# A change to a kernel

A Trainium2 kernel in raw Bass. Each change is traced through the code before it is run; then its result is given, and at the end why.

## The inputs

From the reference program:

~~~python
D_MODEL = 2048
BATCH = 1
SEQ = 256
DEPTH = 1
DEC_BATCH = 8
DEC_SEQ = 8
PAST_LEN = 256
PAGE_SIZE = 128
HEAD_DIM = 128
NSA_HEADS = 8
NSA_KV_HEADS = 2
NSA_GROUP = NSA_HEADS // NSA_KV_HEADS
CMP_LEN = 32
CMP_STRIDE = 16
SEL_BLOCK = 64
SEL_TOP_N = 16
WINDOW = 512
FORCE_BONUS = 1.0e4
MOBA_HEADS = 4
MOBA_BLOCK = 256
MOBA_TOP_K = 3
MEM_HEADS = 4
N_MEM = 256
NSA_Q_BLOCK = 64
MOBA_Q_BLOCK = 32
NSA_WIDTH = NSA_HEADS * HEAD_DIM
NSA_KV_WIDTH = NSA_KV_HEADS * HEAD_DIM
MOBA_WIDTH = MOBA_HEADS * HEAD_DIM
MEM_WIDTH = MEM_HEADS * HEAD_DIM
N_BRANCH = 3
IN_SPLITS = (NSA_WIDTH, 2 * NSA_KV_WIDTH, 2 * NSA_KV_WIDTH, 2 * NSA_KV_WIDTH, 3 * NSA_HEADS, NSA_WIDTH,
             MOBA_WIDTH, 2 * MOBA_WIDTH, MOBA_WIDTH, MEM_WIDTH, MEM_WIDTH, N_BRANCH * D_MODEL)
IN_WIDTH = sum(IN_SPLITS)
RMS_EPS = 1e-6
NEG_INF = -1e30
kernel_name = 'hybrid_nsa_moba_memory_step'
_drawn_inputs = setup_inputs
def setup_inputs(seed: int = 0) -> dict:
    key = jax.random.key(seed)
    ks = jax.random.split(key, 24)
    f32 = jnp.float32
    n_pages = PAST_LEN // PAGE_SIZE
    n_pool = (5 * DEC_BATCH * n_pages + 3) // 4
    win_rows = min(WINDOW, PAST_LEN)
    def nrm(k, shape, scale):
        return jax.random.normal(k, shape, f32) * scale
    page_table = jax.random.permutation(ks[0], n_pool)[:DEC_BATCH * n_pages].reshape(DEC_BATCH, n_pages).astype(jnp.int32)
    return {
        'x_prompt': nrm(ks[1], (BATCH, SEQ, D_MODEL), 1.0),
        'x_sample': nrm(ks[2], (DEC_BATCH, DEC_SEQ, D_MODEL), 1.0),
        'cache_cmp_kv': nrm(ks[3], (DEPTH, n_pool, PAGE_SIZE, 2, NSA_KV_HEADS, HEAD_DIM), 1.0),
        'cache_sel_kv': nrm(ks[4], (DEPTH, n_pool, PAGE_SIZE, 2, NSA_KV_HEADS, HEAD_DIM), 1.0),
        'cache_moba_kv': nrm(ks[5], (DEPTH, n_pool, PAGE_SIZE, 2, MOBA_HEADS, HEAD_DIM), 1.0),
        'cache_win_kv': nrm(ks[6], (DEPTH, DEC_BATCH, win_rows, 2, NSA_KV_HEADS, HEAD_DIM), 1.0),
        'cache_mem_kv': nrm(ks[7], (DEPTH, DEC_BATCH, N_MEM, 2, MEM_HEADS, HEAD_DIM), 1.0),
        'page_table': page_table,
        'mem_prompt': nrm(ks[8], (BATCH, N_MEM, D_MODEL), 1.0),
        'norm_g': 1.0 + nrm(ks[9], (DEPTH, D_MODEL), 0.1),
        'w_in': nrm(ks[10], (DEPTH, D_MODEL, IN_WIDTH), D_MODEL ** -0.5),
        'phi_pos': nrm(ks[11], (DEPTH, 2, CMP_LEN, HEAD_DIM), 0.1),
        'phi_w1': nrm(ks[12], (DEPTH, 2, CMP_LEN, HEAD_DIM, HEAD_DIM), (CMP_LEN * HEAD_DIM) ** -0.5),
        'phi_w2': nrm(ks[13], (DEPTH, 2, HEAD_DIM, HEAD_DIM), HEAD_DIM ** -0.5),
        'mem_norm_g': 1.0 + nrm(ks[14], (DEPTH, D_MODEL), 0.1),
        'w_mem_kv': nrm(ks[15], (DEPTH, D_MODEL, 2 * MEM_WIDTH), D_MODEL ** -0.5),
        'w_br_nsa': nrm(ks[16], (DEPTH, NSA_WIDTH, D_MODEL), NSA_WIDTH ** -0.5),
        'w_br_moba': nrm(ks[17], (DEPTH, MOBA_WIDTH, D_MODEL), MOBA_WIDTH ** -0.5),
        'w_br_mem': nrm(ks[18], (DEPTH, MEM_WIDTH, D_MODEL), MEM_WIDTH ** -0.5),
        'w_out': nrm(ks[19], (DEPTH, D_MODEL, D_MODEL), D_MODEL ** -0.5),
        'final_norm_g': 1.0 + nrm(ks[20], (D_MODEL,), 0.1),
    }
def setup_inputs(seed=0):
    import zlib
    import numpy as np
    out = dict(_drawn_inputs(seed))
    spreads = {}
    factors = {'phi_pos': 5.805}
    for name, (base, spread) in spreads.items():
        noise = np.random.default_rng([zlib.crc32(name.encode()), seed]).standard_normal(out[name].shape)
        drawn = base * np.exp(spread * noise) if base else spread * noise
        out[name] = jnp.asarray(drawn.astype(out[name].dtype))
    for name, factor in factors.items():
        out[name] = (out[name] * factor).astype(out[name].dtype)
    return out
~~~

## The kernel

This version passes the check below. Parts that the changes do not touch are left out, as marked.

~~~python
import numpy as np
import concourse.bass as bass
from concourse import mybir
from contextlib import ExitStack
P = 128
D_MODEL, SEQ, DEC_BATCH, DEC_SEQ, PAST, PAGE = 2048, 256, 8, 8, 256, 128
HD, NSA_H, GROUPS, MOBA_H, MEM_H, N_MEM = 128, 8, 2, 4, 4, 256
REP = NSA_H // GROUPS
CMP_LEN, CMP_STRIDE = 32, 16
N_CMP = SEQ // CMP_STRIDE - 1
EPS = 1e-6
NEG = -1e30
KB = D_MODEL // P
N_SMP = DEC_BATCH * DEC_SEQ
TOK = SEQ + N_SMP
HEADS = NSA_H + MOBA_H + MEM_H
PAGES = PAST // PAGE
KEYS_S = PAST + DEC_SEQ
SEQS = DEC_BATCH + 1
SCALE = HD ** -0.5
W_CMP, W_SEL, W_WIN, W_GN = 1024, 1536, 2048, 2560
W_ZN, W_QB, W_KB, W_ZB, W_QM, W_ZM, W_GM = 2584, 3608, 4120, 5144, 5656, 6168, 6680
NG = 3 * NSA_H
J_K, J_MEM, J_CMP, J_Q, J_PHI, J_V, J_Z, J_G0, J_MRG, J_OUT, J_END = 0, 4, 8, 10, 16, 20, 24, 32, 40, 64, 72
NGP = 32
# ... lines 26 to 28 left out
ALU = mybir.AluOpType
ACT = mybir.ActivationFunctionType
AX = mybir.AxisListType.X
class Chain:
    def __init__(self, eng, sem):
        self.eng, self.sem, self.n, self.reg, self.per, self.at = eng, sem, 0, None, 0, 0
    def loop(self, reg, per):
        self.reg, self.per, self.at = reg, per, 0
    def end(self, trips):
        assert self.at == self.per, ("chain", self.at, self.per)
        self.n += self.per * trips
        self.reg, self.at = None, 0
    def add(self, ins):
        self.at += 1
        ins.then_inc(self.sem, 1)
        return self.n + self.at if self.reg is None else self.reg * self.per + (self.n + self.at)
    def wait(self, mark):
        self.eng.wait_ge(self.sem, mark)
    def link(self, ins):
        self.wait(self.add(ins))
    def settle(self):
        self.n, self.at = self.n + self.at, 0
def build(nc, A):
    ctx = ExitStack()
    with ctx:
        def sem(name):
            return ctx.enter_context(nc.semaphore(name))
        BASE = 16512
        LIMIT = 229344
        ctx.enter_context(nc.sbuf_tensor("arena", [P, (LIMIT - BASE) // 4 - 64], f32))
        top = [BASE]
        def at(name, shape, dt, offset):
            size = 4 * int(np.prod(shape[1:]))
            assert offset % 32 == 0 and offset + size <= LIMIT - 64, (name, offset, size)
            return nc.alloc_sbuf_tensor_at(name, shape, dt, offset=offset)
        def fixed(name, shape, dt=f32):
            t = at(name, shape, dt, top[0])
            top[0] += -(-4 * int(np.prod(shape[1:])) // 32) * 32
            return t
        raw = fixed("raw", [P, 2, KB, P])
        w_hi = fixed("w_hi", [P, 2, KB, P], f32r)
        w_lo = fixed("w_lo", [P, 2, KB, P], f32r)
# ... lines 71 to 73 left out
        ones = fixed("ones", [P, P])
# ... lines 75 to 85 left out
        st = fixed("st", [P, 16])
# ... lines 87 to 94 left out
        F = top[0]
        Z_, O_, Q_, K_, V_, G_ = F, F + 20480, F + 40960, F + 61440, F + 81920, F + 94208
        x_t = at("x_t", [P, KB, TOK], f32, Z_)
        m_t = at("m_t", [P, KB, N_MEM], f32, Q_)
        m_lo = at("m_lo", [P, KB, N_MEM], f32r, Q_)
        m_hi = at("m_hi", [P, KB, N_MEM], f32r, O_)
# ... lines 101 to 103 left out
        m_ss = at("m_ss", [P, N_MEM], f32, V_ + 3840)
# ... lines 105 to 107 left out
        v_rows = at("v_rows", [P, 2, 12 * P], f32, V_)
        rt = at("rt", [P, 2, TOK], f32, V_)
        v_new = at("v_new", [P, 8, P], f32, G_)
        v_tmp = at("v_tmp", [P, 2, TOK], f32, G_ + 4608)
        inv_m = at("inv_m", [P, N_MEM], f32, G_ + 7168)
# ... lines 113 to 168 left out
        y_out = fixed("y_out", [P, KB, TOK])
        y_sq = fixed("y_sq", [P, 2, TOK])
        y_ss = fixed("y_ss", [P, TOK])
        bank = [ctx.enter_context(nc.psum_tensor(f"bank{n}", [P, 512], f32)) for n in range(8)]
        W, (S0, S1, S2, P0, P1, OB) = bank[:2], bank[2:]
        gate_dram = nc.dram_tensor("gate_scratch", [N_SMP, NG], f32, kind="Internal").ap()
        vnew_dram = nc.dram_tensor("vnew_scratch", [N_SMP, 8 * P], f32, kind="Internal").ap()
        def two(name):
            return [sem(f"{name}{u}") for u in range(2)]
        raw_ready, hi_ready, lo_ready, mm_done, w_free = [two(n) for n in ("raw_ready", "hi_ready", "lo_ready", "mm_done", "w_free")]
        v_out, g12_rdy = two("v_out"), two("g12_rdy")
        m_in, x_in, raw0_in, raw1_in = [[sem(f"{name}{n}") for n in range(4)] for name in ("m_in", "x_in", "raw0_in", "raw1_in")]
        (gains_in, ones_rdy, wg0_rdy, hi1_rdy, lo1_rdy, x_squared, m_squared, x_summed, m_summed, ss_done, rms_v, rms_r, hi_x, lo_x, hi_m, lo_m, gn_in, gn_rdy, gn_done, gn_copied,
         consts_in, g_turned, g_tanh, g_rows, pages_in, cmp_in, pos_in, own_cmp, hid_x, hid_e, hid_rdy, kc_done,
         kc_rdy, v_turned, v_rows_rdy, kv_out, gate_wr, gate_rd, vnew_wr, win_wr) = [sem(n) for n in (
             "gains_in ones_rdy wg0_rdy hi1_rdy lo1_rdy x_squared m_squared x_summed m_summed ss_done rms_v rms_r hi_x lo_x hi_m lo_m gn_in gn_rdy gn_done gn_copied "
             "consts_in g_turned g_tanh g_rows pages_in cmp_in pos_in own_cmp hid_x hid_e hid_rdy kc_done "
             "kc_rdy v_turned v_rows_rdy kv_out gate_wr gate_rd vnew_wr win_wr").split()]
        (s_ready, vc_rdy, max_rdy, exp_done, p_ready, pt_ready, pt_copied, o_ready, o_copied, z_rdy, z_tanh, z_done, g0_rdy,
         smp_saved, pt_win_copied) = [sem(n) for n in ("s_ready vc_rdy max_rdy exp_done p_ready pt_ready pt_copied o_ready "
                                        "o_copied z_rdy z_tanh z_done g0_rdy smp_saved pt_win_copied").split()]
        (b_staged, kt_in, vs_in, bs_ready, bvc_rdy, bmax_rdy, bexp_done, bp_ready, bpt_ready, bpt_copied, brow_ready,
         brow_copied, bo_ready, bo_copied, pad_zero, new_zero, pc_zero, pb_zero, bias_in) = [
            sem(n) for n in ("b_staged kt_in vs_in bs_ready bvc_rdy bmax_rdy bexp_done bp_ready bpt_ready bpt_copied "
                             "brow_ready brow_copied bo_ready bo_copied pad_zero new_zero pc_zero pb_zero bias_in").split()]
        (oz_rdy, oz_hi_rdy, oz_lo_rdy, mrg_rdy, mrg_hi_rdy, mrg_lo_rdy, y_in, y_sums, y_ssd, y_v, y_r, y_rdy, y_wr) = [
            sem(n) for n in ("oz_rdy oz_hi_rdy oz_lo_rdy mrg_rdy mrg_hi_rdy mrg_lo_rdy y_in y_sums y_ssd y_v y_r "
# ... lines 196 to 199 left out
        def one(t, idx, n=TOK, first=0):
            return t[:, bass.ds(idx, 1), first:first + n].rearrange("p a c -> p (a c)")
        def cross_rows(i, q):
            flat = p_x[:].rearrange("p q n -> p (q n)")
            if i >= MOBA_H:
                return p_x[:, q, :]
            return flat[:, P:3 * P] if q else flat[:, 0:P]
        @block.sync
        def _(sp):
            def weight_tile(u, j):
                sp.wait_ge(lo_ready[u], j + 1)
                sp.dma_start(raw[:, u, :, :].rearrange("p k c -> p (k c)"),
                             A["stream"][bass.ds(j * 2 + u, 1), :, :].rearrange("a p c -> p (a c)")
                             ).then_inc(raw_ready[u], 16)
            def weight_tiles(j0, j1):
                with sp.Fori(j0, j1) as j:
                    for u in range(2):
                        weight_tile(u, j)
            def memory_rows(n):
                sp.dma_start(m_t[:, 4 * n:4 * n + 4, :], A["m_t"][:, 4 * n:4 * n + 4, :]).then_inc(m_in[n], 16)
            def page_of(b, n):
                return sp.value_load(pages[0:1, b * PAGES + n:b * PAGES + n + 1], min_val=0, max_val=A["n_pool"] - 1)
            def compression_page(b, n):
                page = page_of(b, n)
                for c in range(2):
                    sp.dma_start(cmp_t[:, c, 2 * b:2 * b + 2, n * PAGE:(n + 1) * PAGE],
                                 A["cmp_pages"][bass.ds(page, 1), c, :, :, :].rearrange("a p g r -> p (a g) r")).then_inc(cmp_in, 16)
            for u in range(2):
                sp.sem_inc(raw_ready[u], 16)
            sp.dma_start(gains[:], A["gains"]).then_inc(gains_in, 16)
            for n in range(4):
                sp.dma_start(raw[:, 0, 4 * n:4 * n + 4, :].rearrange("p k c -> p (k c)"),
                             A["stream"][0, :, 4 * n * P:(4 * n + 4) * P]).then_inc(raw0_in[n], 16)
                sp.dma_start(x_t[:, 4 * n + 2:4 * n + 4, :], A["x_t"][:, 4 * n + 2:4 * n + 4, :]).then_inc(x_in[n], 16)
            sp.wait_ge(mm_done[0], 2)
            for u in range(2):
                weight_tile(u, 1)
# ... lines 237 to 249 left out
            def load_keys(b):
                for n in range(PAGES):
                    page = page_of(b, n)
                    sp.dma_start(kt_nsa[:, 0:2, n * PAGE:(n + 1) * PAGE],
                                 A["sel_k"][bass.ds(page, 1)].rearrange("a p g r -> p (a g) r")).then_inc(kt_in, 16)
                    sp.dma_start(kt_moba[:, :, n * PAGE:(n + 1) * PAGE],
                                 A["moba_k"][bass.ds(page, 1)].rearrange("a p g r -> p (a g) r")).then_inc(kt_in, 16)
                sp.dma_start(kt_nsa[:, 2:4, 0:PAST], A["win_k"][b]).then_inc(kt_in, 16)
                sp.dma_start(kt_mem[:], A["mem_k"][b]).then_inc(kt_in, 16)
            def load_values(b):
                for n in range(PAGES):
                    page = page_of(b, n)
                    sp.dma_start(vs_sel[:, n, :], A["sel_v"][bass.ds(page, 1)].rearrange("a p c -> p (a c)")).then_inc(vs_in, 16)
                    sp.dma_start(vs_moba[:, n, :], A["moba_v"][bass.ds(page, 1)].rearrange("a p c -> p (a c)")).then_inc(vs_in, 16)
                sp.dma_start(vs_win[:], A["win_v"][b].rearrange("n p c -> p n c")).then_inc(vs_in, 16)
                sp.dma_start(vs_mem[:], A["mem_v"][b].rearrange("n p c -> p n c")).then_inc(vs_in, 16)
                sp.dma_start(vs_new[0:DEC_SEQ, :], vnew_dram[b * DEC_SEQ:(b + 1) * DEC_SEQ, :]).then_inc(vs_in, 16)
# ... lines 267 to 370 left out
        def _(act):
            def split_hi(u, j):
                act.wait_ge(raw_ready[u], j * 16 + 16)
                act.wait_ge(mm_done[u], j + 1)
                nc.scalar.activation(w_hi[:, u], raw[:, u], ACT.Copy).then_inc(hi_ready[u], 1)
            act.sem_inc(v_rows_rdy, 2)
            for n in range(4):
# ... lines 378 to 381 left out
            def high_part(hi, x, gain, n, done):
                for kb in range(4 * n, 4 * n + 4):
                    nc.scalar.activation(hi[:, kb, :], x[:, kb, :], ACT.Identity, scale=gains[:, gain, kb:kb + 1]).then_inc(done, 1)
            def square(sq, x, n, done):
                nc.scalar.activation(sq[:, 4 * n:4 * n + 4], x[:, 4 * n:4 * n + 4], ACT.Square).then_inc(done, 1)
# ... lines 387 to 392 left out
            for n in range(4):
                act.wait_ge(raw1_in[n], 16)
                nc.scalar.activation(w_hi[:, 1, 4 * n:4 * n + 4], raw[:, 1, 4 * n:4 * n + 4], ACT.Copy).then_inc(hi1_rdy, 1)
            act.sem_inc(hi_ready[1], 1)
            for u in range(2):
# ... lines 398 to 411 left out
            act.wait_ge(rms_v, 1)
            nc.scalar.activation(inv[:], rt[:, 0, :], ACT.Sqrt).then_inc(rms_r, 1)
            high_part(m_hi, m_t, 1, 3, hi_m)
            for u in range(2):
                split_hi(u, 3)
            for u in range(2):
                split_hi(u, J_MEM)
            act.wait_ge(rms_v, 2)
            nc.scalar.activation(inv_m[:], rt[:, 0, 0:N_MEM], ACT.Sqrt).then_inc(rms_r, 1)
            act.wait_ge(g_turned, 1)
            nc.scalar.activation(gate_rows[:], P0[:, 0:384].rearrange("p (n c) -> p n c", c=P)[:, :, 0:NG],
                                 ACT.Tanh, scale=0.5).then_inc(g_tanh, 1)
            def turned_v(u, n, idx, m, new):
                act.wait_ge(v_turned, n + 1)
                tb = (P0, P1)[u]
                if new is not None:
                    nc.scalar.activation(v_new[64:P, bass.ds(new, 1), :].rearrange("p a c -> p (a c)"),
                                         tb[64:P, 256:384], ACT.Copy)
                nc.scalar.activation(v_rows[:, :, bass.ds(idx * P, P)],
                                     tb[:, 0:256].rearrange("p (n d) -> p n d", n=2), ACT.Copy).then_inc(v_rows_rdy, 1)
                if new is None:
                    act.dma_start(A["mem_out"][bass.ds(m + 4, 1)].rearrange("a p c -> p (a c)"), v_tmp[:, u, 0:N_MEM]).then_inc(v_out[u], 16)
                else:
                    act.dma_start(A["kv_out"][bass.ds(m + 12, 1)].rearrange("a p c -> p (a c)"), v_tmp[:, u, :]).then_inc(v_out[u], 16)
            with act.Fori(0, 2) as k:
                for u in range(2):
                    split_hi(u, k + (J_MEM + 1))
            with act.Fori(0, 2) as k:
                for u in range(2):
                    split_hi(u, k + (J_MEM + 3))
                for u in range(2):
                    turned_v(u, k * 2 + u, k * 2 + (8 + u), k * 2 + u, None)
            with act.Fori(0, J_PHI - J_CMP - 1) as k:
                for u in range(2):
                    split_hi(u, k + (J_CMP + 1))
            def hidden_tanh(c):
                act.wait_ge(hid_x, c + 1)
                nc.scalar.activation(he[:, c, 0:270], hx[:, c, 0:270], ACT.Tanh, scale=0.5).then_inc(hid_e, 1)
            for k in range(4):
                split_hi(0, J_PHI + k)
                if k == 2:
# ... lines 453 to 456 left out
            def value_pair(k):
                for u in range(2):
                    split_hi(u, k + (J_V + 1))
                for u in range(2):
                    turned_v(u, k * 2 + (4 + u), k * 2 + u, k * 2 + u, k * 2 + u)
            def softmax_rows(p, n, bias):
                nc.scalar.activation(p, p, ACT.Exp, bias=bias, accum_out=sums[:, n:n + 1]).then_inc(exp_done, 1)
# ... lines 464 to 478 left out
            def sample_exps(b):
                act.wait_ge(bmax_rdy, b * 3 + 1)
                nc.scalar.activation(pb_nsa[:, 0:KEYS_S], pb_nsa[:, 0:KEYS_S], ACT.Exp, bias=nmx[:, 0:1], accum_out=sums[:, 0:1]).then_inc(bexp_done, 1)
                nc.scalar.activation(pb_nsa[0:64, 288:288 + N_CMP], S0[0:64, 272:272 + N_CMP], ACT.Exp, bias=nmx[0:64, 1:2],
                                     accum_out=sums[0:64, 1:2]).then_inc(bexp_done, 1)
                act.wait_ge(bmax_rdy, b * 3 + 2)
                nc.scalar.activation(pb_moba[:, 0:KEYS_S], pb_moba[:, 0:KEYS_S], ACT.Exp, bias=nmx[:, 2:3], accum_out=sums[:, 2:3]).then_inc(bexp_done, 1)
                act.wait_ge(bmax_rdy, b * 3 + 3)
                nc.scalar.activation(pb_mem[:], S2[:, 0:N_MEM], ACT.Exp, bias=nmx[:, 3:4], accum_out=sums[:, 3:4]).then_inc(bexp_done, 1)
            def z_tanh_tile(u, i):
                split_hi(u, i + (J_Z + 1))
                act.wait_ge(z_rdy, i * 2 + u + 1)
                if i + u:
                    act.wait_ge(z_done, i * 2 + u)
                nc.scalar.activation(z_tmp[:], z_t[:, i * 2 + u, :], ACT.Tanh, scale=0.5).then_inc(z_tanh, 1)
            prompt_exps(0)
            value_pair(3)
# ... lines 496 to 509 left out
            def gate0_tile(u, b):
                split_hi(u, b + (J_G0 + 1))
                act.wait_ge(w_free[u], b + (J_G0 + 2))
                nc.scalar.activation(g0_t[:, b * 2 + u, :], g0_t[:, b * 2 + u, :], ACT.Tanh, scale=0.5).then_inc(g0_rdy, 1)
# ... lines 514 to 521 left out
            def oz_high(h0, h1):
                for h in range(h0, h1):
                    act.wait_ge(oz_rdy, h + 1)
                    nc.scalar.activation(oz_hi[:, h, :], oz[:, h % 2, :], ACT.Copy).then_inc(oz_hi_rdy, 1)
# ... lines 526 to 544 left out
        def _(dve):
            ch = Chain(dve, dve_chain)
            def split_lo(u, j):
                dve.wait_ge(hi_ready[u], j + 1)
                nc.vector.tensor_tensor(w_lo[:, u], raw[:, u], w_hi[:, u].bitcast(f32), ALU.subtract).then_inc(lo_ready[u], 1)
# ... lines 550 to 556 left out
            def root_input(n, total, v_sem):
                nc.vector.tensor_scalar(rt[:, 0, 0:n], total, 1.0 / D_MODEL, EPS, ALU.mult, ALU.add).then_inc(v_sem, 1)
            def inverse_root(n, out, r_sem, count):
                v, t, y = rt[:, 0, 0:n], rt[:, 1, 0:n], out[:, 0:n]
                dve.wait_ge(r_sem, count)
                ch.link(nc.vector.reciprocal(y, y))
                ch.link(nc.vector.tensor_tensor(t, y, y, ALU.mult))
                ch.link(nc.vector.tensor_tensor(t, t, v, ALU.mult))
                ch.link(nc.vector.tensor_scalar(t, t, -0.5, 1.5, ALU.mult, ALU.add))
                ch.link(nc.vector.tensor_tensor(y, y, t, ALU.mult))
            def low_part(lo, x, hi, gain, n, ready, done):
                for kb in range(4 * n, 4 * n + 4):
                    dve.wait_ge(ready, kb + 1)
                    nc.vector.scalar_tensor_tensor(lo[:, kb, :], x[:, kb, :], gains[:, gain, kb:kb + 1], hi[:, kb, :].bitcast(f32),
                                                   ALU.mult, ALU.subtract).then_inc(done, 1)
            def key_tile(n, bk, j):
                dve.wait_ge(mm_done[n % 2], j + 2)
                nc.vector.tensor_tensor(kv_t[:, 4 + n, :], bk[:, 0:TOK], inv[:], ALU.mult).then_inc(w_free[n % 2], 1)
            def gained(w, kbs, width):
                g = gains[:, 0, kbs].unsqueeze(2).to_broadcast([P, kbs.stop - kbs.start, width])
                return nc.vector.tensor_tensor(w, w, g, ALU.mult)
            def first_low(n):
                dve.wait_ge(hi1_rdy, n + 1)
                nc.vector.tensor_tensor(w_lo[:, 1, 4 * n:4 * n + 4], raw[:, 1, 4 * n:4 * n + 4], w_hi[:, 1, 4 * n:4 * n + 4].bitcast(f32),
                                        ALU.subtract).then_inc(lo1_rdy, 1)
            def add_quarter(sq, n, squared, summed):
                dve.wait_ge(squared, n + 1)
                nc.vector.tensor_tensor(sq[:, 0:4], sq[:, 0:4], sq[:, 4 * n:4 * n + 4], ALU.add).then_inc(summed, 1)
                dve.wait_ge(summed, n)
            def add_last(sq, total, summed):
                nc.vector.tensor_tensor(sq[:, 0:2], sq[:, 0:2], sq[:, 2:4], ALU.add).then_inc(summed, 1)
                dve.wait_ge(summed, 4)
                nc.vector.tensor_tensor(total, sq[:, 0, :], sq[:, 1, :], ALU.add).then_inc(summed, 1)
            dve.wait_ge(gains_in, 16)
            for n in range(4):
# ... lines 592 to 596 left out
            dve.wait_ge(gn_in, 32)
            gained(w_gn[:], slice(0, KB), NGP).then_inc(gn_rdy, 1)
            low_part(h_lo, x_t, h_hi, 0, 2, hi_x, lo_x)
            first_low(0)
# ... lines 601 to 623 left out
            dve.wait_ge(gn_done, 1)
            nc.vector.tensor_tensor(v_tmp[:, 0, :], P0[:, 0:TOK], inv[:], ALU.mult).then_inc(gn_copied, 1)
            split_lo(0, 3)
            key_tile(4, key_banks[4], 2)
            for n in range(1, 4):
                add_quarter(m_sq, n, m_squared, m_summed)
            split_lo(1, 3)
            key_tile(5, key_banks[5], 2)
            add_last(m_sq, m_ss[:], m_summed)
            for u in range(2):
                split_lo(u, J_MEM)
                key_tile(6 + u, W[u], 3)
            dve.wait_ge(ss_done, 2)
            root_input(N_MEM, P1[:, 0:N_MEM], rms_v)
            inverse_root(N_MEM, inv_m, rms_r, 2)
            ch.settle()
            dve.wait_ge(g_tanh, 1)
            nc.vector.tensor_scalar(gate_rows[:], gate_rows[:], 0.5, 0.5, ALU.mult, ALU.add).then_inc(g_rows, 1)
            dve.wait_ge(g_rows, 1)
            dve.wait_ge(consts_in, 6 * 16)
            gc = gate_rows[:, 0:2, :].rearrange("p q (h k) -> p q h k", k=3)[:, :, :, 0]
            nc.vector.tensor_tensor(gc, gc, vis_cmp[:], ALU.mult).then_inc(g_rows, 1)
            for k in range(2):
                for u in range(2):
                    dve.wait_ge(mm_done[u], J_MEM + 2 + k)
                    nc.vector.tensor_tensor(kv_t[:, 12 + 2 * k + u, 0:N_MEM], ((S0, S1), W)[k][u][:, 0:N_MEM], inv_m[:], ALU.mult).then_inc(w_free[u], 1)
                    split_lo(u, J_MEM + 1 + k)
            def value_tile(u, j, m, n, scale):
                dve.wait_ge(mm_done[u], j + 2)
                dve.wait_ge(v_out[u], m * 16 + 16)
                nc.vector.tensor_tensor(v_tmp[:, u, 0:n], W[u][:, 0:n], scale[:, 0:n], ALU.mult).then_inc(w_free[u], 1)
                split_lo(u, j + 1)
            with dve.Fori(0, 2) as k:
                for u in range(2):
                    value_tile(u, k + (J_MEM + 2), k, N_MEM, inv_m)
            for k in range(2):
                for u in range(2):
                    dve.wait_ge(mm_done[u], J_CMP + k + 2)
                    ch.link(nc.vector.tensor_tensor(kv_t[:, 2 * k + u, :], W[u][:, 0:TOK], inv[:], ALU.mult))
                    dve.sem_inc(w_free[u], 1)
                    rows = kv_t[:, 2 * k + u, 0:SEQ].rearrange("p (g n s) -> p g s n", g=PAGES, s=CMP_STRIDE)
                    nc.vector.tensor_copy(cmp_t[:, k, 2 * DEC_BATCH + u, :].rearrange("p (g s n) -> p g s n", g=PAGES, s=CMP_STRIDE),
                                          rows).then_inc(own_cmp, 1)
                    split_lo(u, J_CMP + k + 1)
            ch.settle()
            def query_tile(u, j, slot):
                dve.wait_ge(mm_done[u], j + 2)
                nc.vector.scalar_tensor_tensor(slot, W[u][:, 0:TOK], SCALE, inv[:], ALU.mult, ALU.mult).then_inc(w_free[u], 1)
                split_lo(u, j + 1)
            with dve.Fori(0, J_PHI - J_Q - 1) as k:
                for u in range(2):
                    query_tile(u, k + J_Q, one(q_t, k * 2 + u))
            query_tile(0, J_PHI - 1, q_t[:, 10, :])
            dve.wait_ge(mm_done[1], J_PHI + 1)
            nc.vector.scalar_tensor_tensor(q_t[:, 11, :], W[1][:, 0:TOK], SCALE, inv[:], ALU.mult, ALU.mult).then_inc(w_free[1], 1)
            def hidden_in(c):
                bk = (S0, S1)[c]
                ch.link(nc.vector.tensor_copy(st[:, c:c + 1], bk[:, 289:290]))
                nc.vector.tensor_scalar_add(hx[:, c, 0:270].rearrange("p (q n) -> p q n", n=N_CMP),
                                            bk[:, 1:289].rearrange("p (q n) -> p q n", n=CMP_STRIDE)[:, :, 0:N_CMP],
                                            st[:, c:c + 1]).then_inc(hid_x, 1)
            def hidden_out(c):
                dve.wait_ge(hid_e, c + 1)
                ch.link(nc.vector.tensor_scalar(he[:, c, 0:270], he[:, c, 0:270], 0.5, 0.5, ALU.mult, ALU.add))
                nc.vector.tensor_tensor(hid[:, c, :], hx[:, c, 0:270], he[:, c, 0:270], ALU.mult).then_inc(hid_rdy, 1)
            for k in range(4):
                query_tile(0, J_PHI + k, q_t[:, 12 + k, :])
                dve.wait_ge(mm_done[1], J_PHI + k + 2)
                dve.sem_inc(hi_ready[1], 1)
                dve.sem_inc(lo_ready[1], 1)
# ... lines 694 to 698 left out
            dve.wait_ge(kc_done, 1)
            nc.vector.tensor_copy(kc[:].rearrange("p s n -> p (s n)"), S2[:, 0:270]).then_inc(kc_rdy, 1)
            def prompt_softmax(i):
                slope = slopes[:, i:i + 1]
# ... lines 703 to 730 left out
                def scale_p(p, n, q, br):
                    return nc.vector.tensor_scalar(p, p, rsc[:, n:n + 1], gate_rows[:, q, i * 3 + br:i * 3 + br + 1],
                                                   ALU.mult, ALU.mult)
# ... lines 734 to 782 left out
            def z_scaled(u, i):
                dve.wait_ge(mm_done[u], i + (J_Z + 2))
                ch.link(nc.vector.tensor_tensor(z_t[:, i * 2 + u, :], W[u][:, 0:TOK], inv[:], ALU.mult))
                dve.sem_inc(w_free[u], 1)
                dve.sem_inc(z_rdy, 1)
                split_lo(u, i + (J_Z + 1))
            def z_gated(u, i):
                slot = z_t[:, i * 2 + u, :]
                dve.wait_ge(z_tanh, i * 2 + (u + 1))
                nc.vector.scalar_tensor_tensor(slot, z_tmp[:], 1.0, slot, ALU.add, ALU.mult).then_inc(z_done, 1)
# ... lines 793 to 811 left out
            def gate0_scaled(u, b):
                dve.wait_ge(mm_done[u], b + (J_G0 + 2))
                nc.vector.tensor_tensor(g0_t[:, b * 2 + u, :], W[u][:, 0:TOK], inv[:], ALU.mult).then_inc(w_free[u], 1)
# ... lines 815 to 830 left out
            def oz_split(h0, h1):
                for h in range(h0, h1, 2):
                    for u in range(2):
                        if h:
                            dve.wait_ge(oz_lo_rdy, h + u - 1)
                        nc.vector.scalar_tensor_tensor(oz[:, u, :], o_t[:, h + u, :], 0.5, z_t[:, h + u, :], ALU.mult,
                                                       ALU.mult).then_inc(oz_rdy, 1)
                    for u in range(2):
                        dve.wait_ge(oz_hi_rdy, h + u + 1)
                        nc.vector.tensor_tensor(oz_lo[:, h + u, :], oz[:, u, :], oz_hi[:, h + u, :].bitcast(f32),
                                                ALU.subtract).then_inc(oz_lo_rdy, 1)
# ... lines 842 to 887 left out
        def _(pe):
            for u in range(2):
                pe.sem_inc(mm_done[u], 1)
            def part(u, j, hi, lo, n, kbs, out=None, first=0, last=KB - 1, spare=False):
                if kbs[0] == 0:
                    pe.wait_ge(lo_ready[u], j + 2)
                    if not spare:
                        pe.wait_ge(w_free[u], j + 1)
                out = W[u] if out is None else out
                for kb in kbs:
                    nc.tensor.matmul(out[:, 0:n], w_hi[:, u, kb, :], hi[:, kb, :], start=(kb == first), stop=False)
                    nc.tensor.matmul(out[:, 0:n], w_hi[:, u, kb, :], lo[:, kb, :], start=False, stop=False)
                    mm = nc.tensor.matmul(out[:, 0:n], w_lo[:, u, kb, :], hi[:, kb, :], start=False, stop=(kb == last))
                if kbs[-1] == KB - 1:
                    mm.then_inc(mm_done[u], 1)
            ALL, PART_A, PART_B, PART_C = range(KB), range(0, 5), range(5, 10), range(10, KB)
            def turn_value(u, n, blocks):
                pe.wait_ge(v_rows_rdy, n + 1)
                for m, first in enumerate((0, P, TOK - P)[:blocks]):
                    mm = nc.tensor.transpose((P0, P1)[u][:, m * P:(m + 1) * P], v_tmp[:, u, first:first + P], ident[:])
                mm.then_inc(v_turned, 1)
            pe.wait_ge(ones_rdy, 1)
            for n in range(16):
                nc.tensor.matmul(P1[:, 0:P], ones[:], ones[:], start=True, stop=True)
            for kb in range(KB):
                if kb % 4 == 0:
                    pe.wait_ge(x_in[kb // 4], 32)
                    pe.wait_ge(wg0_rdy, kb // 4 + 1)
                mm = nc.tensor.matmul(W[0][:, 0:TOK], raw[:, 0, kb, :], x_t[:, kb, :], start=(kb == 0), stop=(kb == KB - 1))
            mm.then_inc(mm_done[0], 1)
            pe.wait_ge(gn_rdy, 1)
            for m in range(4):
# ... lines 920 to 923 left out
            for kb in range(KB):
                if kb % 4 == 0:
                    pe.wait_ge(lo1_rdy, kb // 4 + 1)
                pe.wait_ge(lo_x, kb + 1)
                nc.tensor.matmul(W[1][:, 0:TOK], w_hi[:, 1, kb, :], h_hi[:, kb, :], start=(kb == 0), stop=False)
                nc.tensor.matmul(W[1][:, 0:TOK], w_hi[:, 1, kb, :], h_lo[:, kb, :], start=False, stop=False)
                mm = nc.tensor.matmul(W[1][:, 0:TOK], w_lo[:, 1, kb, :], h_hi[:, kb, :], start=False, stop=(kb == KB - 1))
            mm.then_inc(mm_done[1], 1)
            part(0, 1, h_hi, h_lo, TOK, ALL, S0, spare=True)
            part(1, 1, h_hi, h_lo, TOK, ALL, S1, spare=True)
            pe.wait_ge(x_summed, 5)
            nc.tensor.matmul(P1[:, 0:TOK], ones[:], x_ss[:], start=True, stop=True).then_inc(ss_done, 1)
            part(0, 2, h_hi, h_lo, TOK, ALL, S2, spare=True)
            part(1, 2, h_hi, h_lo, TOK, ALL, OB, spare=True)
            for u in range(2):
                pe.wait_ge(w_free[u], 2)
                part(u, 3, h_hi, h_lo, TOK, ALL, spare=True)
            pe.wait_ge(m_summed, 5)
            pe.wait_ge(rms_v, 1)
            nc.tensor.matmul(P1[:, 0:N_MEM], ones[:], m_ss[:], start=True, stop=True).then_inc(ss_done, 1)
            pe.wait_ge(gn_copied, 1)
            for m, first in enumerate((0, P, TOK - P)):
                mm = nc.tensor.matmul(P0[:, m * P:m * P + NGP], v_tmp[:, 0, first:first + P], fold[:], start=True, stop=True)
            mm.then_inc(g_turned, 1)
            pe.wait_ge(lo_m, KB)
            for u in range(2):
                pe.wait_ge(w_free[u], 3)
                part(u, J_MEM, m_hi, m_lo, N_MEM, ALL, (S0, S1)[u], spare=True)
            for u in range(2):
                pe.wait_ge(w_free[u], 5)
                part(u, J_MEM + 1, m_hi, m_lo, N_MEM, ALL, spare=True)
            pe.wait_ge(consts_in, 6 * 16)
            pe.wait_ge(g_tanh, 1)
            with pe.Fori(0, 2) as k:
                for u in range(2):
                    part(u, k + (J_MEM + 2), m_hi, m_lo, N_MEM, ALL)
                for u in range(2):
                    pe.wait_ge(w_free[u], k + (J_MEM + 4))
                    turn_value(u, k * 2 + u, 2)
            for j in range(J_CMP, J_CMP + 2):
                for u in range(2):
                    part(u, j, h_hi, h_lo, TOK, ALL)
            with pe.Fori(0, J_PHI - J_Q) as k:
                for u in range(2):
                    part(u, k + J_Q, h_hi, h_lo, TOK, ALL)
            pe.wait_ge(cmp_in, 16 * PAGES * 2 * DEC_BATCH)
            pe.wait_ge(pos_in, 16)
            pe.wait_ge(own_cmp, 4)
            blocks = cmp_t[:].rearrange("p c q (g s n) -> p c s q g n", g=PAGES, s=CMP_STRIDE)
            width = (2 * SEQS + 1) * CMP_STRIDE
            for k in range(4):
# ... lines 975 to 978 left out
                for s in range(CMP_STRIDE):
                    mm = nc.tensor.matmul(out, raw[:, 1, s, :], blocks[:, c, s], start=(m + s == 0),
                                          stop=(m == 1 and s == CMP_STRIDE - 1), skip_group_check=True)
                mm.then_inc(mm_done[1], 1)
            pe.wait_ge(hid_rdy, 1)
            nc.tensor.matmul(S2[:, 0:270], w_phi2[:, 0, :], hid[:, 0, :], start=True, stop=True).then_inc(kc_done, 1)
            def value_pair(k):
                for u in range(2):
                    part(u, k + J_V, h_hi, h_lo, TOK, ALL)
                for u in range(2):
                    pe.wait_ge(w_free[u], k + (J_V + 2))
                    turn_value(u, k * 2 + (u + 4), 3)
            def prompt_scores(i):
# ... lines 992 to 1073 left out
            def sample_turn(b):
                for n, (bk, p) in enumerate(((P0, pb_nsa), (P1, pb_moba), (S2, pb_mem))):
                    pe.wait_ge(bp_ready, b * 3 + (n + 1))
                    for m in range(3 if n < 2 else 2):
                        mm = nc.tensor.transpose(bk[:, m * P:(m + 1) * P], p[:, m * P:(m + 1) * P], ident[:])
                    mm.then_inc(bpt_ready, 1)
# ... lines 1080 to 1107 left out
            def sample_columns(b):
                pe.wait_ge(brow_copied, b + 1)
                pe.wait_ge(bo_copied, b)
                nc.tensor.matmul(OB[:, 384:448], o_rows[:, 0, :], pick_nsa[:], start=True, stop=True)
                nc.tensor.matmul(OB[:, 448:480], o_rows[:, 1, :], pick_x[:], start=True, stop=True)
                nc.tensor.matmul(OB[:, 480:512], o_rows[:, 2, :], pick_x[:], start=True, stop=True).then_inc(bo_ready, 1)
# ... lines 1114 to 1162 left out
            pe.wait_ge(y_sums, 2 * KB + 1)
            nc.tensor.matmul(S0[:, 0:TOK], ones[:], y_ss[:], start=True, stop=True).then_inc(y_ssd, 1)
def kernel(**inputs):
    import concourse.bacc as bacc
    from concourse.bass_utils import run_bass_kernel_spmd
    a = {k: np.asarray(v) for k, v in inputs.items()}
    n_pool = a["cache_sel_kv"].shape[1]
    def tiles(m, c0, n):
        return m[:, c0:c0 + n * P].reshape(KB, P, n, P).transpose(2, 1, 0, 3).reshape(n, P, KB * P)
    w_in = a["w_in"][0]
    w_br = np.concatenate([a["w_br_nsa"][0], a["w_br_moba"][0], a["w_br_mem"][0]], 0)
    sel, win, mob = tiles(w_in, W_SEL, 4), tiles(w_in, W_WIN, 4), tiles(w_in, W_KB, 8)
    g = tiles(w_in, W_GM, 48)
    br = tiles(w_br, 0, KB)
    merge = [x for k in range(KB // 2) for x in (g[16 + 2 * k:18 + 2 * k], g[32 + 2 * k:34 + 2 * k], br[2 * k:2 * k + 2])]
    w_q = np.concatenate([tiles(w_in, 0, 8), tiles(w_in, W_QB, 4), tiles(w_in, W_QM, 4)], 0)
    phi = a["phi_w1"][0].reshape(2, 2, CMP_STRIDE, HD, HD).transpose(0, 1, 3, 2, 4).reshape(4, P, KB * P)
    stream = np.concatenate([
        sel[:2], win[:2], mob[:4], tiles(a["w_mem_kv"][0], 0, 8), tiles(w_in, W_CMP, 4), w_q[:12],
        np.stack([w_q[12:], phi], 1).reshape(8, P, KB * P), sel[2:], win[2:], mob[4:],
        tiles(w_in, W_ZN, 8), tiles(w_in, W_ZB, 4), tiles(w_in, W_ZM, 4), g[:16], *merge, tiles(a["w_out"][0], 0, KB)], 0)
    assert stream.shape[0] == 2 * J_END
    def blocks_t(x):
        return x.reshape(-1, KB, P).transpose(2, 1, 0)
    def keys_t(x):
        return x.transpose(0, 3, 2, 1)
    q, s = np.arange(SEQ)[:, None], np.arange(SEQ)[None, :]
    dist = np.where(s <= q, s - q, NEG).astype(np.float32)
# ... lines 1191 to 1198 left out
    slopes = np.tile(np.concatenate([s_nsa, s_moba, np.zeros(4)]).astype(np.float32), (P, 1))
    t, s = np.arange(DEC_SEQ)[:, None] + PAST, np.arange(KEYS_S)[None, :]
    d_smp = np.where(s <= t, s - t, NEG)
    bias_nsa = np.tile((s_nsa[:, None, None] * d_smp).reshape(64, KEYS_S), (2, 1)).astype(np.float32)
# ... lines 1203 to 1211 left out
    host = {
        "w_gn": w_gn, "fold": np.tile(np.eye(NGP, dtype=np.float32), (P // NGP, 1)),
# ... lines 1214 to 1223 left out
        "moba_k": keys_t(moba_c[:, :, 0]), "moba_v": moba_c[:, :, 1].reshape(n_pool, PAGE, -1),
        "win_k": keys_t(win_c[:, :, 0]), "win_v": win_c[:, :, 1].reshape(DEC_BATCH, 2, P, -1),
        "mem_k": keys_t(mem_c[:, :, 0]), "mem_v": mem_c[:, :, 1].reshape(DEC_BATCH, 2, P, -1),
        "cache_win": win_c.reshape(DEC_BATCH, PAST, -1),
        "dist": dist, "mask_cmp": mask_cmp, "vis_cmp": vis, "slopes": slopes,
        "pick_nsa": np.tile(np.eye(64, dtype=np.float32), (2, 1)),
        "pick_x": np.kron(np.eye(4), np.eye(32, DEC_SEQ)).astype(np.float32),
        "bias_nsa": bias_nsa, "bias_moba": bias_moba.reshape(P, KEYS_S), "ident": np.eye(P, dtype=np.float32),
    }
    out_shapes = {"y_out": (KB, P, TOK), "kv_out": (20, P, TOK), "mem_out": (8, P, N_MEM), "win_old": (DEC_BATCH, PAST, 4 * HD)}
    nc = bacc.Bacc("TRN2", target_bir_lowering=False, num_devices=1)
    A, arrays = {"n_pool": n_pool}, {}
    for name, v in host.items():
        arrays["in_" + name] = np.ascontiguousarray(v)
        A[name] = nc.dram_tensor("in_" + name, v.shape, mybir.dt.from_np(v.dtype), kind="ExternalInput").ap()
    for name, shape in out_shapes.items():
        A[name] = nc.dram_tensor("out_" + name, shape, f32, kind="ExternalOutput").ap()
    build(nc, A)
    res = run_bass_kernel_spmd(nc, [arrays], core_ids=[0]).results[0]
    y = res["out_y_out"].reshape(D_MODEL, TOK).T
    kv = res["out_kv_out"].transpose(2, 0, 1)
    mem = res["out_mem_out"].transpose(2, 0, 1)
    def pick(ks, vs):
        both = np.stack([kv[:, ks], kv[:, vs]], 1)
        return both[:SEQ][None, None], both[SEQ:].reshape(1, DEC_BATCH, DEC_SEQ, 2, -1, HD)
    cmp_p, cmp_s = pick([0, 1], [2, 3])
    sel_p, sel_s = pick([4, 5], [12, 13])
    win_p, win_s = pick([6, 7], [14, 15])
    mob_p, mob_s = pick([8, 9, 10, 11], [16, 17, 18, 19])
    win_all = np.concatenate([res["out_win_old"].reshape(1, DEC_BATCH, PAST, 2, GROUPS, HD), win_s], 2)
    out = (y[:SEQ].reshape(1, SEQ, D_MODEL), y[SEQ:].reshape(DEC_BATCH, DEC_SEQ, D_MODEL),
           cmp_p, sel_p, mob_p, win_p, np.stack([mem[:, :4], mem[:, 4:]], 1)[None, None],
           cmp_s, sel_s, mob_s, win_all)
    return tuple(np.ascontiguousarray(v) for v in out)
~~~

## The check

Each version is built for the chip and then run in the instruction-level simulator with its race detector on. The run must end, and the outputs must be finite and agree with the reference within bounds. A version can fail by a data race, a semaphore race, a deadlock, NaN or inf, wrong values, a read of memory that it has not written, or a refusal by the build. The simulator fills memory that was never written with NaN and refuses most reads of bytes that still belong to an earlier tile.

## Change 1, to the kernel above

~~~diff
--- before.py
+++ after.py
@@ -180,10 +180,10 @@
         m_in, x_in, raw0_in, raw1_in = [[sem(f"{name}{n}") for n in range(4)] for name in ("m_in", "x_in", "raw0_in", "raw1_in")]
         (gains_in, ones_rdy, wg0_rdy, hi1_rdy, lo1_rdy, x_squared, m_squared, x_summed, m_summed, ss_done, rms_v, rms_r, hi_x, lo_x, hi_m, lo_m, gn_in, gn_rdy, gn_done, gn_copied,
          consts_in, g_turned, g_tanh, g_rows, pages_in, cmp_in, pos_in, own_cmp, hid_x, hid_e, hid_rdy, kc_done,
-         kc_rdy, v_turned, v_rows_rdy, kv_out, gate_wr, gate_rd, vnew_wr, win_wr) = [sem(n) for n in (
+         kc_rdy, im_v, im_r, im_rdy, v_turned, v_rows_rdy, kv_out, gate_wr, gate_rd, vnew_wr, win_wr) = [sem(n) for n in (
              "gains_in ones_rdy wg0_rdy hi1_rdy lo1_rdy x_squared m_squared x_summed m_summed ss_done rms_v rms_r hi_x lo_x hi_m lo_m gn_in gn_rdy gn_done gn_copied "
              "consts_in g_turned g_tanh g_rows pages_in cmp_in pos_in own_cmp hid_x hid_e hid_rdy kc_done "
-             "kc_rdy v_turned v_rows_rdy kv_out gate_wr gate_rd vnew_wr win_wr").split()]
+             "kc_rdy im_v im_r im_rdy v_turned v_rows_rdy kv_out gate_wr gate_rd vnew_wr win_wr").split()]
         (s_ready, vc_rdy, max_rdy, exp_done, p_ready, pt_ready, pt_copied, o_ready, o_copied, z_rdy, z_tanh, z_done, g0_rdy,
          smp_saved, pt_win_copied) = [sem(n) for n in ("s_ready vc_rdy max_rdy exp_done p_ready pt_ready pt_copied o_ready "
                                         "o_copied z_rdy z_tanh z_done g0_rdy smp_saved pt_win_copied").split()]
@@ -418,29 +418,34 @@
                 split_hi(u, J_MEM)
             act.wait_ge(rms_v, 2)
             nc.scalar.activation(inv_m[:], rt[:, 0, 0:N_MEM], ACT.Sqrt).then_inc(rms_r, 1)
+            act.wait_ge(im_v, 1)
+            nc.scalar.activation(st[:, 10:12], st[:, 8:10], ACT.Sqrt).then_inc(im_r, 1)
             act.wait_ge(g_turned, 1)
             nc.scalar.activation(gate_rows[:], P0[:, 0:384].rearrange("p (n c) -> p n c", c=P)[:, :, 0:NG],
                                  ACT.Tanh, scale=0.5).then_inc(g_tanh, 1)
             def turned_v(u, n, idx, m, new):
                 act.wait_ge(v_turned, n + 1)
                 tb = (P0, P1)[u]
-                if new is not None:
-                    nc.scalar.activation(v_new[64:P, bass.ds(new, 1), :].rearrange("p a c -> p (a c)"),
-                                         tb[64:P, 256:384], ACT.Copy)
+                nc.scalar.activation(v_new[64:P, bass.ds(new, 1), :].rearrange("p a c -> p (a c)"),
+                                     tb[64:P, 256:384], ACT.Copy)
                 nc.scalar.activation(v_rows[:, :, bass.ds(idx * P, P)],
                                      tb[:, 0:256].rearrange("p (n d) -> p n d", n=2), ACT.Copy).then_inc(v_rows_rdy, 1)
-                if new is None:
-                    act.dma_start(A["mem_out"][bass.ds(m + 4, 1)].rearrange("a p c -> p (a c)"), v_tmp[:, u, 0:N_MEM]).then_inc(v_out[u], 16)
-                else:
-                    act.dma_start(A["kv_out"][bass.ds(m + 12, 1)].rearrange("a p c -> p (a c)"), v_tmp[:, u, :]).then_inc(v_out[u], 16)
+                act.dma_start(A["kv_out"][bass.ds(m + 12, 1)].rearrange("a p c -> p (a c)"), v_tmp[:, u, :]).then_inc(v_out[u], 16)
             with act.Fori(0, 2) as k:
                 for u in range(2):
                     split_hi(u, k + (J_MEM + 1))
             with act.Fori(0, 2) as k:
                 for u in range(2):
                     split_hi(u, k + (J_MEM + 3))
-                for u in range(2):
-                    turned_v(u, k * 2 + u, k * 2 + (8 + u), k * 2 + u, None)
+            act.wait_ge(im_rdy, 1)
+            for n in range(2):
+                act.wait_ge(mm_done[n], J_MEM + 5)
+            for n in range(2):
+                nc.scalar.activation(v_rows[:, n, 8 * P:12 * P], (S2, OB)[n][:], ACT.Copy, scale=st[:, 10 + n:11 + n]).then_inc(v_rows_rdy, 2)
+            act.wait_ge(v_rows_rdy, 2 + 4)
+            for n in range(2):
+                act.dma_start(A["memv_out"][n * P:(n + 1) * P], v_rows[:, n, 8 * P:12 * P]).then_inc(v_out[n], 16)
+                act.sem_inc(v_out[n], 16)
             with act.Fori(0, J_PHI - J_CMP - 1) as k:
                 for u in range(2):
                     split_hi(u, k + (J_CMP + 1))
@@ -635,7 +640,15 @@
                 key_tile(6 + u, W[u], 3)
             dve.wait_ge(ss_done, 2)
             root_input(N_MEM, P1[:, 0:N_MEM], rms_v)
+            nc.vector.tensor_scalar(st[:, 8:10], P1[:, N_MEM:N_MEM + 2], 1.0 / D_MODEL, EPS, ALU.mult, ALU.add).then_inc(im_v, 1)
             inverse_root(N_MEM, inv_m, rms_r, 2)
+            v, y, t = st[:, 8:10], st[:, 10:12], st[:, 12:14]
+            dve.wait_ge(im_v, 1)
+            dve.wait_ge(im_r, 1)
+            ch.link(nc.vector.reciprocal(y, y))
+            ch.link(nc.vector.scalar_tensor_tensor(t, y, -0.5, y, ALU.mult, ALU.mult))
+            ch.link(nc.vector.tensor_tensor(t, t, v, ALU.mult))
+            nc.vector.scalar_tensor_tensor(y, t, 1.5, y, ALU.add, ALU.mult).then_inc(im_rdy, 1)
             ch.settle()
             dve.wait_ge(g_tanh, 1)
             nc.vector.tensor_scalar(gate_rows[:], gate_rows[:], 0.5, 0.5, ALU.mult, ALU.add).then_inc(g_rows, 1)
@@ -655,7 +668,8 @@
                 split_lo(u, j + 1)
             with dve.Fori(0, 2) as k:
                 for u in range(2):
-                    value_tile(u, k + (J_MEM + 2), k, N_MEM, inv_m)
+                    dve.sem_inc(w_free[u], 1)
+                    split_lo(u, k + (J_MEM + 3))
             for k in range(2):
                 for u in range(2):
                     dve.wait_ge(mm_done[u], J_CMP + k + 2)
@@ -940,6 +954,8 @@
                 part(u, 3, h_hi, h_lo, TOK, ALL, spare=True)
             pe.wait_ge(m_summed, 5)
             pe.wait_ge(rms_v, 1)
+            for n in range(2):
+                nc.tensor.matmul(P1[:, N_MEM + n:N_MEM + n + 1], m_ss[:, n * P:(n + 1) * P], ones[:, 0:1], start=True, stop=True)
             nc.tensor.matmul(P1[:, 0:N_MEM], ones[:], m_ss[:], start=True, stop=True).then_inc(ss_done, 1)
             pe.wait_ge(gn_copied, 1)
             for m, first in enumerate((0, P, TOK - P)):
@@ -954,12 +970,20 @@
                 part(u, J_MEM + 1, m_hi, m_lo, N_MEM, ALL, spare=True)
             pe.wait_ge(consts_in, 6 * 16)
             pe.wait_ge(g_tanh, 1)
-            with pe.Fori(0, 2) as k:
-                for u in range(2):
-                    part(u, k + (J_MEM + 2), m_hi, m_lo, N_MEM, ALL)
-                for u in range(2):
-                    pe.wait_ge(w_free[u], k + (J_MEM + 4))
-                    turn_value(u, k * 2 + u, 2)
+            for u in range(2):
+                pe.wait_ge(w_free[u], 4)
+            for t in range(4):
+                u, j = t % 2, J_MEM + 2 + t // 2
+                pe.wait_ge(lo_ready[u], j + 2)
+                for i in range(4):
+                    kb = 4 * t + i
+                    high, low = (w[:, u, 4 * i:4 * i + 4, :].rearrange("p k c -> p (k c)") for w in (w_hi, w_lo))
+                    for n in range(2):
+                        out, rows = (S2, OB)[n], slice(n * P, (n + 1) * P)
+                        nc.tensor.matmul(out[:], m_hi[:, kb, rows], high, start=(kb == 0), stop=False)
+                        nc.tensor.matmul(out[:], m_lo[:, kb, rows], high, start=False, stop=False)
+                        mm = nc.tensor.matmul(out[:], m_hi[:, kb, rows], low, start=False, stop=(kb == KB - 1))
+                mm.then_inc(mm_done[u], 1)
             for j in range(J_CMP, J_CMP + 2):
                 for u in range(2):
                     part(u, j, h_hi, h_lo, TOK, ALL)
@@ -1178,7 +1202,8 @@
     w_q = np.concatenate([tiles(w_in, 0, 8), tiles(w_in, W_QB, 4), tiles(w_in, W_QM, 4)], 0)
     phi = a["phi_w1"][0].reshape(2, 2, CMP_STRIDE, HD, HD).transpose(0, 1, 3, 2, 4).reshape(4, P, KB * P)
     stream = np.concatenate([
-        sel[:2], win[:2], mob[:4], tiles(a["w_mem_kv"][0], 0, 8), tiles(w_in, W_CMP, 4), w_q[:12],
+        sel[:2], win[:2], mob[:4], tiles(a["w_mem_kv"][0], 0, 4),
+        a["w_mem_kv"][0][:, 512:].reshape(4, 4, P, 512).transpose(0, 2, 1, 3).reshape(4, P, KB * P), tiles(w_in, W_CMP, 4), w_q[:12],
         np.stack([w_q[12:], phi], 1).reshape(8, P, KB * P), sel[2:], win[2:], mob[4:],
         tiles(w_in, W_ZN, 8), tiles(w_in, W_ZB, 4), tiles(w_in, W_ZM, 4), g[:16], *merge, tiles(a["w_out"][0], 0, KB)], 0)
     assert stream.shape[0] == 2 * J_END
@@ -1230,7 +1255,7 @@
         "pick_x": np.kron(np.eye(4), np.eye(32, DEC_SEQ)).astype(np.float32),
         "bias_nsa": bias_nsa, "bias_moba": bias_moba.reshape(P, KEYS_S), "ident": np.eye(P, dtype=np.float32),
     }
-    out_shapes = {"y_out": (KB, P, TOK), "kv_out": (20, P, TOK), "mem_out": (8, P, N_MEM), "win_old": (DEC_BATCH, PAST, 4 * HD)}
+    out_shapes = {"y_out": (KB, P, TOK), "kv_out": (20, P, TOK), "mem_out": (4, P, N_MEM), "memv_out": (N_MEM, 4 * P), "win_old": (DEC_BATCH, PAST, 4 * HD)}
     nc = bacc.Bacc("TRN2", target_bir_lowering=False, num_devices=1)
     A, arrays = {"n_pool": n_pool}, {}
     for name, v in host.items():
@@ -1252,6 +1277,6 @@
     mob_p, mob_s = pick([8, 9, 10, 11], [16, 17, 18, 19])
     win_all = np.concatenate([res["out_win_old"].reshape(1, DEC_BATCH, PAST, 2, GROUPS, HD), win_s], 2)
     out = (y[:SEQ].reshape(1, SEQ, D_MODEL), y[SEQ:].reshape(DEC_BATCH, DEC_SEQ, D_MODEL),
-           cmp_p, sel_p, mob_p, win_p, np.stack([mem[:, :4], mem[:, 4:]], 1)[None, None],
+           cmp_p, sel_p, mob_p, win_p, np.stack([mem, res["out_memv_out"].reshape(N_MEM, MEM_H, HD)], 1)[None, None],
            cmp_s, sel_s, mob_s, win_all)
     return tuple(np.ascontiguousarray(v) for v in out)
~~~

### Trace

1. The diff, hunk by hunk.
 - Semaphores: adds `im_v`, `im_r`, `im_rdy`.
 - ScalarE: adds a Sqrt from `st[:, 8:10]` to `st[:, 10:12]`. `turned_v` loses its memory branch. Its four memory calls give way to two scaled copies from S2 and OB into `v_rows[:, n, 1024:1536]` and two DMAs to `memv_out`.
 - VectorE: adds the root input and one Newton step on `st` columns 8 to 13. The memory `value_tile` calls become `sem_inc(w_free)` plus `split_lo`.
 - TensorE: adds two one-column matmuls into P1 columns 256 and 257. Memory `part` and `turn_value` calls become a loop over t into S2 and OB.
 - Host: repacks stream tiles 12 to 15, shrinks `mem_out` to 4, adds `memv_out`.

2. Name lists. Both the tuple and the string gain the three names after `kc_rdy` and before `v_turned`. The order matches, so no semaphore is swapped.

3. Added sums in P1. Is the bank free? `pe.wait_ge(rms_v, 1)` follows the read of the x sums, and `pe.wait_ge(m_summed, 5)` covers `m_ss`. Each new matmul has K=128, M=128, N=1, start and stop both set. The following `P1[:, 0:N_MEM]` matmul with start set clears written bits over the bank but not data, as the Trainium skill's PSUM page states, and nothing accumulates there. Its `ss_done` increment comes last, and matmuls complete in program order, so `dve.wait_ge(ss_done, 2)` covers columns 256 and 257 too.

4. The small root. VectorE writes `st[:, 8:10]` with `im_v`; ScalarE waits `im_v` 1 and writes `st[:, 10:12]` with `im_r`; VectorE waits both. Reciprocal gives y = 1/sqrt(v); t = -0.5·y·y; t = t·v; y = (t+1.5)·y. That is a right Newton step. Each dependent pair is linked through the chain, and `im_rdy` carries the last write to ScalarE. ScalarE takes `rms_v` 2, then `im_v` 1, and VectorE issues both before its first wait on `rms_r` 2, so no cycle forms.

5. Weight splits for tiles 6 and 7. Could `w_lo` be overwritten while tile 6 is read, now that the wait on `mm_done` in `value_tile` is gone? `split_lo(u, 7)` waits `hi_ready[u]` 8. That increment comes from `split_hi(u, 7)`, which waits `mm_done[u]` 8. `mm_done` starts at 1, so 8 means tile 6 has finished. At k=1, `split_lo(u, 8)` needs `hi_ready` 9, behind `mm_done` 9, tile 7. The order is kept transitively.

6. The new matmul loop. t=0: u=0, j=6, waits `lo_ready[0]` 8, kb 0 to 3. t=1: u=1, j=6, kb 4 to 7. t=3: u=1, j=7, waits `lo_ready[1]` 9, kb 12 to 15, stop at kb 15. `mm_done[0]` and `mm_done[1]` both reach 9, which is `J_MEM + 5`, the value ScalarE awaits before reading S2 and OB. The output is 512 fp32 columns, one bank exactly. The moving operand `high` is 4·128 = 512 contiguous columns, and the stationary is 128 by 128.

7. Are S2 and OB free before t=0? They last held key tiles from `part(0, 2, ...)` and `part(1, 2, ...)`. `key_tile(4)` and `key_tile(5)` come before `key_tile(6 + u)`, each adding one to `w_free`. The loop waits `w_free[u]` 4, and the earlier `part` at `J_MEM + 1` already waited 5. `key_banks` is defined in left-out lines, but those waits pass all eight key tiles.

8. `w_free` totals. The memory loop gave two increments per u and still does, now as sequencer increments. They may fire before an earlier VectorE instruction completes. The next wait on the count in `part(u, J_CMP)` is for 9, while the waits for 4 and 5 were needed before PE produced the tiles leading here. The total needed still includes every counted read of W, so an early sequencer increment cannot replace a missing one.

9. Host layout. `reshape(4, 4, P, 512).transpose(0, 2, 1, 3)` puts rows (4t+i)·128+p at tile t, block i. Stream index 12+t equals 2j+u for t=0..3. The kernel uses kb = 4t+i against that block. Output rows are tokens, columns are 4 heads of 128; `memv_out` is (256, 512), reshaped to (256, 4, 128). The values agree with the reference layout.

10. `v_out` and `v_rows_rdy`. `v_out[n]` formerly gained 2·16 from memory DMAs; now 16 by DMA and 16 by `sem_inc`. The next `value_tile` waits only at the whole sum. `v_rows_rdy` starts at 2 and formerly gained 4; two copies with an increment of 2 give 6. The Trainium skill's overview says compute semaphores go by 1; whether the builder refuses a 2 here is not shown, so no fault is claimed. `v_rows` columns 1024 to 1535 of n=0 lie at V_+4096 to 6143, overlapping `m_ss` at V_+3840; its last reader, the P1 matmuls, finished before `ss_done` 2, far upstream of `im_rdy`.

11. The waits and increments of the removed blocks include one more semaphore: `mm.then_inc(v_turned, 1)` in `turn_value`. The old memory loop called it for n=0,1,2,3, taking `v_turned` from 0 to 4. ScalarE consumed these with `act.wait_ge(v_turned, n + 1)`, that is 1 to 4. What replaces those four? The new PE loop increments only `mm_done`; the new ScalarE lines touch `v_rows_rdy` and `v_out`. No changed line adds to `v_turned`.

12. Follow it to the value pairs. ScalarE's `value_pair(k)` is untouched: `turned_v(u, k * 2 + (4 + u), ...)`, so at k=0, u=0 it waits `v_turned` 5, at u=1 it waits 6. PE's `value_pair(0)` calls `turn_value(0, 4, 3)` and `turn_value(1, 5, 3)`. These wait `v_rows_rdy` 5 and 6, met by 6, and raise `v_turned` to 1 and 2. PE at k=1 calls `turn_value(0, 6, 3)`, waiting `v_rows_rdy` 7, which only `turned_v` on ScalarE can supply. ScalarE holds at `v_turned` 5 with the count at 2. PE cannot go past its own wait. Each waits on the other.

13. Could unseen lines save it? The caller of `value_pair(0)` is in left-out lines, but `value_pair(3)` is printed and needs `v_turned` 11. Four pairs of two transposes supply at most 8. The old count was exact: wait 1 for the first transpose, with the four memory transposes feeding it. A hidden spare increment would have let the old ScalarE read P0 before its transpose. So the shortage of four stands on printed lines.

14. Weighing. Arithmetic, layout, bank reuse and the other counters hold up. The missing four `v_turned` increments are certain on every schedule and stop ScalarE at the first value pair, with TensorE and VectorE behind it. The increment of 2 is only a faint build risk. The forecast is a deadlock in the prompt value phase.

Verdict before the run: it deadlocks (chance of passing: 3 in 100).

### Result

The version deadlocked.

~~~text
DeadlockException: Deadlock detected!
simulate(): machine quiescent with 7 timeline(s) still parked — deadlock:
  Core 0: ACT waits for PE, PE waits for DVE, DVE waits for ACT.
  The program has branches, so an instruction said to be still to come may never run.
  Core 0: ACT is stuck at I-10910 (FusedRegOps, just before kernel.py:429): v_turned (Sem166) is 2 and must be >= 5. PE I-5558 (Matmult, kernel.py:921) adds 1 on each pass of its loop, and PE is stuck in that loop at I-10927; 3 more instructions would add to it.
  Core 0: PE is stuck at I-10927 (FusedRegOps, just before kernel.py:921): w_free0 (Sem108) is 22 and must be >= 23. DVE I-2816 (TensorTensor, kernel.py:667) adds 1 on each pass of its loop, and DVE is stuck in that loop at I-2816; 43 more instructions would add to it.
  Core 0: DVE is stuck at I-2816 (TensorTensor, kernel.py:667): v_out0 (Sem110) is 48 and must be >= 64. ACT I-1735 (DMACopy, kernel.py:433) would add 16, but comes 5 instructions after I-10910, where ACT is stuck; 1 more instruction would add to it.
  Core 0: PL is stuck at I-1383 (DMACopy, kernel.py:335): v_rows_rdy (Sem167) is 6 and must be >= 14. ACT I-1728 (Activation, kernel.py:431) would add 1, but comes 3 instructions after I-10910, where ACT is stuck; 3 more instructions would add to it.
  Core 0: SP is stuck at I-10800 (FusedRegOps, just before kernel.py:211): lo_ready0 (Sem104) is 23 and must be >= 24. DVE I-2818 (TensorTensor, kernel.py:554) adds 1 on each pass of its loop, and DVE is stuck in that loop at I-2816; 42 more instructions would add to it.
~~~

## Trying a fix

Steps 11 to 13 found this fault. The message shows ACT at `v_turned` 2, needing 5: the four increments of the removed memory transposes are missing. A repair can supply 4; one initial increment on TensorE keeps every later target, including any in left-out lines.

~~~diff
--- before.py
+++ after.py
@@ -921,4 +921,5 @@
                     mm = nc.tensor.transpose((P0, P1)[u][:, m * P:(m + 1) * P], v_tmp[:, u, first:first + P], ident[:])
                 mm.then_inc(v_turned, 1)
+            pe.sem_inc(v_turned, 4)
             pe.wait_ge(ones_rdy, 1)
             for n in range(16):
~~~

`v_turned` begins at 4, so the first value transpose makes 5 and the eighth makes 12, exactly what `turned_v` awaits. No count is reached before its transpose ends. `v_rows_rdy` goes from 6 to 14 and `v_out` from 48 upward, as before the change. The remaining risk is a fault the stall hid, such as a left-out use of `st` or S2. Every printed reuse looks ordered, so a pass is likely. Chance of passing: 88 in 100.

The patched version passed the check.

The run confirms that the four initial increments end the stall and that no second fault stood behind it in the simulator; the patched version was not run on a chip. The patch cures the fault: every wait of `turned_v` still needs its own transpose group, because four plus the groups finished reaches n + 1 only then. It gives up no overlap and no part of the change.

## Why change 1 failed

The deciding rule is the code's own arithmetic: a wait on a running count must find every increment that its threshold includes. `turned_v` starts its value pairs at n = 4 and waits for `n + 1`, so it counts four groups of transposes that come before them. Until the change, the memory calls `turn_value(u, k * 2 + u, 2)` supplied those four.

A chip would be harmed: the Trainium skill's page on debugging hangs gives unsatisfiable semaphore waits as a cause of kernel hangs. Not run on a chip.

The trace in hindsight. The forecast was right, and steps 11 and 12 decided it by listing the increments that left with `turn_value`. Step 12 misplaces TensorE's stop: "waiting `v_rows_rdy` 7" with "Each waits on the other". TensorE stops earlier, at `pe.wait_ge(w_free[u], k + (J_V + 2))`, with 22 against 23, and the cycle has three engines: VectorE holds `w_free0` back because it waits for `v_out0`, which ScalarE's `kv_out` DMA would raise.

The missing four in steps 11 and 13 recount correctly, but step 13's "needs `v_turned` 11" is only the u = 0 wait of `value_pair(3)`; its u = 1 wait is for 12, and 12 against 8 is the shortage of four. The results settle step 10's doubt for the build and simulator only: the increment of 2 was accepted, and the patched version keeps it and passes. Step 7 left `key_banks` unseen, as it said.

To carry over. When a change removes calls that increment a shared running semaphore, recount every later wait on that semaphore against the increments that remain. Here the `4 + u` passed to `turned_v` still counted the four that were removed.
